# A change to a kernel

A Trainium2 kernel in raw Bass. Each change is traced through the code before it is run; then its result is given, and at the end why.

## The inputs

From the reference program:

~~~python
D_MODEL = 1024
BATCH = 1
SEQ = 1024
DEPTH = 1
DEC_BATCH = 8
DEC_SEQ = 8
PAST_LEN = 4096
PAGE_SIZE = 128
A_HEADS = 6
A_HEAD_DIM = 64
A_WIDTH = A_HEADS * A_HEAD_DIM
DECAY_LORA = 64
ICLR_LORA = 64
GATE_LORA = 128
A_COLS = 3 * A_WIDTH + DECAY_LORA + ICLR_LORA + GATE_LORA
B_HEADS = 6
B_NOPE_DIM = 64
B_ROPE_DIM = 32
B_V_DIM = 64
B_WIDTH = B_HEADS * B_V_DIM
KV_RANK = 256
ROPE_BASE = 10000.0
B_COLS = B_HEADS * (B_NOPE_DIM + B_ROPE_DIM) + KV_RANK + B_ROPE_DIM
Q_BLOCK = 128
C_GROUPS = 4
C_GROUP_DIM = 64
C_WIDTH = C_GROUPS * C_GROUP_DIM
POOL_WINDOWS = (2, 4, 8, 16)
POOL_PREFIX = 15
IN_COLS = A_COLS + B_COLS + C_WIDTH
D_FF = 2816
CONV_WIDTH = 3
NORM_EPS = 1e-6
GN_EPS = A_HEAD_DIM * 1e-5
kernel_name = 'hymba_rwkv7_mla_pool_convglu_step'
~~~

The reference program's inputs, by name, type and shape:

~~~text
x_prompt: float32 [1, 1024, 1024]
x_sample: float32 [8, 8, 1024]
cache_kv_latent: float32 [1, 320, 128, 256]
cache_k_rope: float32 [1, 320, 128, 32]
page_table: int32 [8, 32]
state_wkv: float32 [1, 8, 6, 64, 64]
state_shift: float32 [1, 8, 1408]
state_pool: float32 [1, 8, 15, 256]
state_conv: float32 [1, 8, 2, 2816]
norm_mix_g: float32 [1, 1024]
w_in: float32 [1, 1024, 2528]
mu_shift: float32 [1, 1408]
decay_w0: float32 [1, 384]
decay_w2: float32 [1, 64, 384]
iclr_a0: float32 [1, 384]
iclr_a2: float32 [1, 64, 384]
gate_g2: float32 [1, 128, 384]
k_k: float32 [1, 384]
k_a: float32 [1, 384]
r_k: float32 [1, 6, 64]
lnx_w: float32 [1, 384]
lnx_b: float32 [1, 384]
kv_norm_g: float32 [1, 256]
w_uk: float32 [1, 256, 6, 64]
w_uv: float32 [1, 256, 6, 64]
pool_w: float32 [1, 4, 64, 64]
pool_scale: float32 [1, 256]
w_out: float32 [1, 1024, 1024]
norm_ffn_g: float32 [1, 1024]
w_up: float32 [1, 1024, 5632]
conv_w: float32 [1, 3, 2816]
conv_b: float32 [1, 2816]
w_down: float32 [1, 2816, 1024]
norm_final_g: float32 [1024]
~~~

## The kernel

This version passes the check below. Parts that the changes do not touch are left out, as marked.

~~~python
from contextlib import ExitStack
import numpy as np
import concourse.bass as bass
from concourse import mybir
ALU = mybir.AluOpType
ACT = mybir.ActivationFunctionType
AX_X = mybir.AxisListType.X
F32 = mybir.dt.float32
F32R = mybir.dt.float32r
I32 = mybir.dt.int32
P = 128
D = 1024
KD = D // P
SEQ = 1024
# ... lines 15 to 17 left out
T = SEQ + NS
TT = (T + P - 1) // P
TPAD = TT * P
NPAGE = 32
# ... lines 22 to 29 left out
ROPE = 32
# ... lines 31 to 37 left out
SCALE = float(HD + ROPE) ** -0.5
# ... lines 39 to 42 left out
OUT_SHAPES = [(1, SEQ, D), (NB, TS, D), (1, 1, SEQ, RANK), (1, 1, SEQ, ROPE), (1, 1, H, HD, HD), (1, 1, A_COLS),
              (1, 1, PRE, CW), (1, 1, 2, DFF), (1, NB, TS, RANK), (1, NB, TS, ROPE), (1, NB, H, HD, HD),
# ... lines 45 to 56 left out
def constants():
# ... lines 58 to 67 left out
    for m in range(P):
        if m % ROPE < ROPE // 2:
            rot[m + ROPE // 2, m] = -1.0
        else:
            rot[m - ROPE // 2, m] = 1.0
    put("rot", rot)
    for tag, chunk, block in (("p", CHUNK, 16), ("s", TS, TS)):
        same = s // chunk == t // chunk
# ... lines 76 to 87 left out
    inv = (f(10000.0) ** (-np.arange(0, ROPE, 2, dtype=f) / f(ROPE))).astype(f)
# ... lines 89 to 99 left out
def build(nc, I, outs, upto="all"):
# ... lines 101 to 103 left out
    with ctx:
# ... lines 105 to 107 left out
        def sem(name):
            stage_sems.append(nc.alloc_semaphore(name))
            return stage_sems[-1]
# ... lines 111 to 154 left out
        at = [0]
# ... lines 156 to 173 left out
        def chain(eng, signal):
            count = [0]
            def link(ins):
                count[0] += 1
                ins.then_inc(signal, 1)
                eng.wait_ge(signal, count[0])
# ... lines 180 to 352 left out
        rp = cw.take(2 * T).rearrange("p (k t) -> p k t", k=2)
# ... lines 354 to 383 left out
        with nc.Block() as block:
# ... lines 385 to 412 left out
            def _(act):
                in_hi(act, 0)
                for i, (cols, (kind, j)) in enumerate(tiles):
# ... lines 416 to 427 left out
                    else:
                        dst = {"qn": qn, "rope": rp, "ckv": ckv}[kind][:, j]
# ... lines 430 to 580 left out
        with nc.Block() as block:
# ... lines 582 to 608 left out
            def _(pool):
                pool.wait_ge(s_cs, 16)
                nc.gpsimd.memset(krT_new, 0.0).then_inc(s_kn, 1)
                for j, (a, c) in enumerate(rope_jobs):
# ... lines 613 to 615 left out
                    nc.gpsimd.tensor_tensor(rp[0:m, a, t0:t0 + n], rp[0:m, a, t0:t0 + n], cs[0:m, 0, t0:t0 + n],
# ... lines 617 to 619 left out
                    nc.gpsimd.tensor_tensor(rp[0:m, a, t0:t0 + n], rp[0:m, a, t0:t0 + n], rot_sin[0:m, t0:t0 + n],
# ... lines 621 to 623 left out
                nc.gpsimd.tensor_copy(krT_new[64:96, :], rp[64:96, 1, SEQ:T])
# ... lines 625 to 627 left out
                for c, (t0, n) in enumerate(CH):
                    dve.wait_ge(c_rt, c + 1)
                    dve.reciprocal(rinv[:, t0:t0 + n], rinv[:, t0:t0 + n]).then_inc(c_ri, 1)
                    dve.wait_ge(c_ri, c + 1)
                    for k in range(2):
                        dve.scalar_tensor_tensor(out=ckv[:, k, t0:t0 + n], in0=ckv[:, k, t0:t0 + n],
                                                 scalar=vec("kv_norm_g", k), in1=rinv[:, t0:t0 + n],
                                                 op0=ALU.mult, op1=ALU.mult).then_inc(c_n, 1)
                for j, (a, c) in enumerate(rope_jobs):
                    t0, n = CH[c]
                    m = P if a == 0 else 96
                    dve.wait_ge(r_mm, j + 1)
                    if j >= 3:
                        dve.wait_ge(r_done, j - 2)
                    dve.tensor_tensor(rot_sin[0:m, t0:t0 + n], PS[3 + j % 3][0:m, 0:n], cs[0:m, 1, t0:t0 + n],
                                      ALU.mult).then_inc(r_sin, 1)
                dve.wait_ge(c_n, 6)
                dve.tensor_copy(ckvT_new, ckv[:, :, SEQ:T])
                for i in range(TT):
                    n = rows_of(i)
                    dve.wait_ge(n_t, i + 1)
                    if i >= 2:
                        dve.wait_ge(s_nat[i % 2], 32 * (i // 2))
                    dve.tensor_copy(nat[0:n, i % 2, :], PS[6 + i % 2][0:n, 0:288]).then_inc(n_cp, 1)
                    if i == TT - 1:
                        dve.tensor_copy(ckv_new, PS[6 + i % 2][0:n, 0:RANK]).then_inc(n_cp, 1)
            @block.tensor
            def _(pe):
                pe.wait_ge(c_sq, 1)
                for c, (t0, n) in enumerate(CH):
                    for k in range(2):
                        last = pe.matmul(PS[c][:, 0:n], ones, sqc[:, k, t0:t0 + n], start=(k == 0), stop=(k == 1))
                    last.then_inc(c_sum, 1)
                for j, (a, c) in enumerate(rope_jobs):
                    t0, n = CH[c]
                    m = P if a == 0 else 96
                    if j >= 3:
                        pe.wait_ge(r_sin, j - 2)
                    pe.matmul(PS[3 + j % 3][0:m, 0:n], C("rot")[0:m, 0:m], rp[0:m, a, t0:t0 + n], start=True,
                              stop=True).then_inc(r_mm, 1)
                pe.wait_ge(s_wk, 32)
                pe.wait_ge(c_n, 6)
                for i in range(8):
                    if i >= 2:
                        pe.wait_ge(v_cp, i - 1)
                    for k in range(2):
                        last = pe.matmul(PS[i % 2][:, 0:AW], ckv[:, k, i * P:(i + 1) * P], w_uv[:, k],
                                         start=(k == 0), stop=(k == 1))
                    last.then_inc(v_mm, 1)
                pe.wait_ge(r_done, 6)
                for i in range(TT):
                    n = rows_of(i)
                    if i >= 2:
                        pe.wait_ge(n_cp, i - 1)
                    for k in range(2):
                        pe.transpose(PS[6 + i % 2][0:n, k * P:(k + 1) * P], ckv[:, k, i * P:i * P + n], ident)
                    pe.transpose(PS[6 + i % 2][0:n, 256:288], rp[64:96, 1, i * P:i * P + n],
                                 ident[64:96, 64:96]).then_inc(n_t, 1)
        if upto == "latent":
            return
        NX = NB // 2
        HT = H * TS
        NG = NPAGE // 4
        NPT = NG + 1
        NL = 5
        EARLY = 2
        loads = [(x, g) for x in range(NX) for g in range(NG)]
        kslot = [res[:, i * 1024:(i + 1) * 1024] for i in range(6)]
        kslot += [wring[:, i * 1024:(i + 1) * 1024] for i in range(4)]
        krr = res[:, 6144:6144 + 2 * NL * P].rearrange("p (s c) -> p s c", s=2 * NL)
        pages = res[:, 7424:7680].bitcast(I32)
        newmask = res[:, 7680:7936].rearrange("p (x c) -> p x c", x=NX)
        kv_pages = I["cache_kv_latent"][0].rearrange("n (p r) c -> n p (r c)", r=4)
        kr_pages = I["cache_k_rope"][0].rearrange("n (p r) c -> n p (r c)", r=4)
        s_pg, s_nm = nc.alloc_semaphore("page_table_in"), nc.alloc_semaphore("tables_in")
        s_k = [[nc.alloc_semaphore(f"rows_in{f}{i}") for i in range(NL)] for f in range(2)]
        s_kx = [nc.alloc_semaphore(f"rope_rows_in{i}") for i in range(NL)]
        def step_of(j):
            return j // NG * NPT + j % NG
        def load_page(eng, f, j, q):
# ... lines 708 to 716 stand in the diff
                              ).then_inc(s_k[f][j % NL], 16)
                if f == 0 or q < 3:
                    eng.dma_start(krr[rows, slot, :], kr_pages[bass.ds(page, 1)].rearrange("a p c -> (a p) c")
                                  ).then_inc(s_k[f][j % NL], 16)
            if f == 0:
                page = load_page(eng, 1, j, 3)
                eng.dma_start(krr[96:P, slot + 1, :], kr_pages[bass.ds(page, 1)].rearrange("a p c -> (a p) c")
                              ).then_inc(s_kx[j % NL], 16)
        new_stage()
        cw = Carve(mla_end + 8 * AW)
        qcat = [cw.take(SEQ) for _ in range(4)]
        stat_a = cw.take(4 * 48).rearrange("p (a i) -> p a i", a=4)
        diag = [cw.take(P) for _ in range(2)]
        kcat = [spare[:, j * SEQ:(j + 1) * SEQ] for j in range(3)] + [kslot[4]]
        prob = [wring[:, j * SEQ:(j + 1) * SEQ] for j in range(2)] + [kslot[5]]
        probT = [wring[:, (4 + j) * 512:(5 + j) * 512] for j in range(4)]
        pairs = [(m, i) for m in range(3) for i in range(8)]
        NQ = len(pairs)
        units = [(q, b0) for q in range(NQ) for b0 in range(0, pairs[q][1] + 1, 4)]
        units_of = {q: [u for u, x in enumerate(units) if x[0] == q] for q in range(NQ)}
        ring, holder, banks_of, freed_by = [0], {}, {}, {}
        def take_banks(use, n):
            banks_of[use] = [(ring[0] + i) % 4 for i in range(n)]
            ring[0] += n
            freed_by[use] = [holder[b] for b in banks_of[use] if b in holder]
            for b in banks_of[use]:
                holder[b] = use
        def keys_before(q):
            if q == 0:
                return 0
            m, i = pairs[q]
            return m + 1 if i == 6 and m < 2 else None
        for q in range(NQ):
            if keys_before(q) is not None:
                take_banks(("keys", keys_before(q)), 2)
# ... lines 752 to 765 stand in the diff
        def copy_weights(eng_copy, eng, u, f):
            q, b0 = units[u]
            n = min(4, pairs[q][1] + 1 - b0) * P
            eng.wait_ge(p_t[f], u + 1)
# ... lines 770 to 780 stand in the diff
                    for f in range(2):
                        h = 2 * m + f
                        dst = qcat[2 * (m % 2) + f]
                        r = HD * f
                        sp.dma_start(dst[r:r + HD, :], qn[r:r + HD, m, 0:SEQ]).then_inc(s_q[m % 2], 16)
                        r = ROPE * (h % 4)
                        o = (64, 32)[f]
                        sp.dma_start(dst[o:o + ROPE, :], rp[r:r + ROPE, h // 4, 0:SEQ]).then_inc(s_q[m % 2], 16)
                    if m == 1:
                        sp.dma_start(newmask, I["c_newmask"].rearrange("q (x c) -> q x c", x=NX)).then_inc(s_nm, 16)
                        sp.wait_ge(s_pg, 16)
                        for j in range(EARLY):
# ... lines 793 to 805 stand in the diff
                        pool.wait_ge(p_rec, it + 1)
                        if q >= 1:
# ... lines 808 to 817 stand in the diff
                    for kind, x in freed_by[use]:
                        if kind == "keys":
                            pe.wait_ge(keys_cp, 4 * (x + 1))
                        else:
                            pe.wait_ge(p_exp, x + 1)
                def keys(m):
                    take(("keys", m))
                    for half, b in enumerate(banks_of["keys", m]):
                        for k in range(2):
                            for f in range(2):
                                h = 2 * m + f
                                last = pe.matmul(PS[b][HD * f:HD * f + HD, :], w_uk[:, k, h * HD:(h + 1) * HD],
                                                 ckv[:, k, 512 * half:512 * half + 512], start=(k == 0),
                                                 stop=(k == 1), skip_group_check=True)
                        last.then_inc(keys_mm, 1)
                def scores(it):
                    (m, i), f = pairs[it // 2], it % 2
# ... lines 835 to 841 stand in the diff
                    for half, b in enumerate(banks_of["item", it]):
                        n = min(512, w - 512 * half)
                        last = pe.matmul(PS[b][:, 0:n], qcat[j][head_rows(f), i * P:(i + 1) * P],
                                         kcat[j][head_rows(f), 512 * half:512 * half + n], start=True, stop=True)
                    last.then_inc(sc_mm, 1)
                def turn(u):
                    q, b0 = units[u]
                    for f in range(2):
                        it = 2 * q + f
                        pe.wait_ge(p_exp, it + 1)
                        if u >= 1:
                            pe.wait_ge(p_cp[f], u)
                        for b in range(min(4, pairs[q][1] + 1 - b0)):
                            last = pe.transpose(PS[4 + f][:, b * P:(b + 1) * P],
                                                prob[it % 3][:, (b0 + b) * P:(b0 + b + 1) * P], ident)
                        last.then_inc(p_t[f], 1)
                def values(u):
                    q, b0 = units[u]
                    m, i = pairs[q]
                    out = PS[6 + q % 2]
                    for f in range(2):
                        pe.wait_ge(p_cp[f], u + 1)
                    if b0 == 0 and q >= 2:
                        pe.wait_ge(o_cp, q - 1)
                    for b in range(b0, min(b0 + 4, i + 1)):
                        for f in range(2):
                            h = 2 * m + f
                            last = pe.matmul(out[HD * f:HD * f + HD, 0:P], vnat[:, b, h * HD:(h + 1) * HD],
                                             probT[2 * (u % 2) + f][:, (b - b0) * P:(b - b0 + 1) * P],
                                             start=(b == 0), stop=(b == i), skip_group_check=True)
                    if u == units_of[q][-1]:
                        pe.wait_ge(p_diag, 2 * q + 2)
                        for f in range(2):
                            last = pe.matmul(out[HD * f:HD * f + HD, P:2 * P], ones[:, 0:HD], diag[f], start=True,
                                             stop=True, skip_group_check=True)
                    last.then_inc(o_mm, 1)
                keys(0)
                scores(0)
                scores(1)
                for q in range(NQ):
                    if q + 1 < NQ:
                        if keys_before(q + 1) is not None:
                            keys(keys_before(q + 1))
                        scores(2 * q + 2)
                    for n, u in enumerate(units_of[q]):
                        turn(u)
                        if n == 0 and q + 1 < NQ:
                            scores(2 * q + 3)
                        if u >= 1:
                            values(u - 1)
                values(len(units) - 1)
            @block.vector
            def _(dve):
                def softmax_max(it):
                    (m, i), f = pairs[it // 2], it % 2
                    w = (i + 1) * P
                    bank = [PS[b] for b in banks_of["item", it]]
                    dve.wait_ge(sc_mm, it + 1)
                    own = bank[-1][:, (i % 4) * P:(i % 4) * P + P]
                    dve.tensor_tensor(own, own, C("causal"), ALU.add).then_inc(sc_masked, 1)
                    n_max = sum(1 + pairs[j // 2][1] // 4 for j in range(it))
                    if w > 512:
                        dve.tensor_reduce(stat_a[:, 0, it:it + 1], bank[0][:, :], AX_X, ALU.max).then_inc(sc_max, 1)
                    dve.wait_ge(sc_masked, it + 1)
                    a = 1 if w > 512 else 0
                    dve.tensor_reduce(stat_a[:, a, it:it + 1], bank[a][:, 0:w - 512 * a], AX_X,
                                      ALU.max).then_inc(sc_max, 1)
                    dve.wait_ge(sc_max, n_max + 1 + a)
                    if a:
                        ins = dve.tensor_scalar(stat_a[:, 0, it:it + 1], stat_a[:, 0, it:it + 1],
                                                stat_a[:, 1, it:it + 1], -SCALE, ALU.max, ALU.mult)
                    else:
                        ins = dve.tensor_scalar(stat_a[:, 0, it:it + 1], stat_a[:, 0, it:it + 1], -SCALE, None,
                                                ALU.mult)
                    ins.then_inc(sc_bias, 1)
                def recips(q):
                    two = slice(2 * q, 2 * q + 2)
                    dve.wait_ge(p_exp, 2 * q + 2)
                    src = stat_a[:, 2, two]
                    if pairs[q][1] >= 4:
                        dve.tensor_tensor(stat_a[:, 1, two], stat_a[:, 1, two], src, ALU.add).then_inc(p_sum, 1)
                        dve.wait_ge(p_sum, sum(1 for _, i in pairs[:q + 1] if i >= 4))
                        src = stat_a[:, 1, two]
                    dve.reciprocal(stat_a[:, 3, two], src).then_inc(p_rec, 2)
                def write_out(q):
                    m, i = pairs[q]
                    out = PS[6 + q % 2]
                    dve.wait_ge(o_mm, units_of[q][-1] + 1)
                    if q >= 1:
                        dve.wait_ge(o_cp, q)
                    dve.tensor_copy(spread, out[:, P:2 * P]).then_inc(o_sp, 1)
# ... lines 933 to 938 stand in the diff
                    if q + 1 < NQ:
                        softmax_max(2 * q + 2)
                    recips(q)
                    for n, u in enumerate(units_of[q]):
                        copy_weights(dve.tensor_copy, dve, u, 0)
                        if n == 0 and q + 1 < NQ:
                            softmax_max(2 * q + 3)
                    if q >= 1:
                        write_out(q - 1)
                write_out(NQ - 1)
            @block.scalar
            def _(act):
                def copy_keys(m):
                    for half, b in enumerate(banks_of["keys", m]):
                        act.wait_ge(keys_mm, 2 * m + half + 1)
                        for f in range(2):
                            rows = slice(HD * f, HD * f + HD)
                            nc.scalar.copy(kcat[2 * (m % 2) + f][rows, 512 * half:512 * half + 512],
                                           PS[b][rows, :]).then_inc(keys_cp, 1)
                def weights(it):
                    q = it // 2
                    w = (pairs[q][1] + 1) * P
                    act.wait_ge(sc_bias, it + 1)
                    if it >= 3:
                        act.wait_ge(p_t[(it - 3) % 2], units_of[(it - 3) // 2][-1] + 1)
                    for j, b in enumerate(banks_of["item", it]):
                        n = min(512, w - 512 * j)
                        ins = nc.scalar.activation(prob[it % 3][:, 512 * j:512 * j + n], PS[b][:, 0:n], ACT.Exp,
                                                   bias=stat_a[:, 0, it:it + 1], scale=SCALE,
                                                   accum_out=stat_a[:, 2 - j, it:it + 1])
                    ins.then_inc(p_exp, 1)
                copy_keys(0)
                weights(0)
                weights(1)
                for q in range(NQ):
                    if q + 1 < NQ:
                        if keys_before(q + 1) is not None:
                            copy_keys(keys_before(q + 1))
                        weights(2 * q + 2)
                    for n, u in enumerate(units_of[q]):
                        copy_weights(nc.scalar.copy, act, u, 1)
                        if n == 0 and q + 1 < NQ:
                            weights(2 * q + 3)
        if upto == "attn":
            return
        new_stage()
        QN = NX * P
        cw = Carve(WORK - 6 * QN)
        q_lat = cw.take(2 * QN).rearrange("p (k q) -> p k q", k=2)
        q_rope = cw.take(4 * QN).rearrange("p (r q) -> p r q", r=4)
        w_ukT = wring[:, 0:3 * RANK].rearrange("p (m c) -> p m c", m=3)
        s_q0, s_qr, wu_t, wu_cp, ql_mm = (sem("queries_cleared"), sem("rope_q_set"), sem("w_uk_turned"),
                                          sem("w_ukT_copied"), sem("q_lat_ready"))
        def by_half(ap, h):
            return ap.rearrange("p (x f c) -> p f x c", x=NX, f=2)[:, :, :, h * TS:(h + 1) * TS]
        def of_sample(ap):
            return ap.rearrange("p (f x t) -> p f x t", f=2, x=NX)
        with nc.Block() as block:
            @block.gpsimd
            def _(pool):
                nc.gpsimd.memset(q_rope[:, 2:4], 0.0).then_inc(s_q0, 1)
                nc.gpsimd.memset(q_lat, 0.0).then_inc(s_q0, 1)
            @block.tensor
            def _(pe):
                for m in range(3):
                    for k in range(2):
                        last = pe.transpose(PS[m][:, k * P:(k + 1) * P], w_uk[:, k, m * P:(m + 1) * P], ident)
                last.then_inc(wu_t, 1)
                pe.wait_ge(wu_cp, 3)
                for h in range(H):
                    r = HD * (h % 2)
                    for k in range(2):
                        last = pe.matmul(PS[4 + k + 2 * (h % 2)][:, (h // 2) * NS:(h // 2 + 1) * NS],
                                         w_ukT[r:r + HD, h // 2, k * P:(k + 1) * P],
                                         qn[r:r + HD, h // 2, SEQ:T], start=True, stop=True)
                last.then_inc(ql_mm, 1)
            def rope_queries(eng_copy, versions):
                for h in range(H):
                    r0 = ROPE * (h % 4)
                    for r in versions:
                        eng_copy(by_half(q_rope[ROPE * r:ROPE * (r + 1), r], h),
                                 of_sample(rp[r0:r0 + ROPE, h // 4, SEQ:T]))
# ... lines 1021 to 1057 left out
        NSTEP = len(steps)
# ... lines 1059 to 1068 left out
        with nc.Block() as block:
            def all_loads(eng, f):
                for j in range(EARLY, len(loads)):
                    if j >= NL:
                        eng.wait_ge(do_mm, step_of(j - NL) + 1)
                    load_rows(eng, j, f)
# ... lines 1075 to 1082 left out
            def _(pe):
# ... lines 1084 to 1097 left out
                def dscores(s):
# ... lines 1099 to 1103 left out
                    if g < NG:
                        j = x * NG + g
# ... lines 1106 to 1124 left out
                def turn_weights(s):
# ... lines 1126 to 1128 left out
                    if steps[s][1] < NG:
# ... lines 1130 to 1134 left out
                def dvalues(s, part_of):
# ... lines 1136 to 1141 left out
                    if g < NG:
                        j = x * NG + g
# ... lines 1144 to 1165 left out
                for s in range(NSTEP):
                    x, g = steps[s]
                    following = s + 1 < NSTEP and steps[s + 1][1] < NG and steps[s + 1]
# ... lines 1169 to 1172 left out
                    if following:
                        turn_keys(following[0] * NG + following[1], 0)
                    if s >= 1:
                        dvalues(s - 1, 0)
                    if following:
                        turn_keys(following[0] * NG + following[1], 1)
# ... lines 1179 to 1181 left out
                for half in range(2):
                    dvalues(NSTEP - 1, half)
# ... lines 1184 to 1194 left out
            def _(dve):
                def copy_keys(j, f):
                    dve.wait_ge(k_t, 2 * j + f + 1)
                    if j >= 2:
                        dve.wait_ge(ds_mm, step_of(j - 2) + 1)
                    dve.tensor_copy(keyT[:, j % 2, f, 0, :], PS[0][:, :]).then_inc(k_cpa, 1)
                def copy_weights(s):
# ... lines 1202 to 1204 left out
                    n, w = (P, 4 * P) if steps[s][1] < NG else (NS, P)
                    dve.tensor_copy(prT[0:n, s % 2, 0:w], PS[5][0:n, 0:w]).then_inc(dp_cp, 1)
                def softmax_max(s):
                    x, g = steps[s]
                    w = 512 if g < NG else NS
                    bank = PS[3 + s % 2]
                    dve.wait_ge(ds_mm, s + 1)
                    if g == NG:
# ... lines 1213 to 1227 left out
                    dve.wait_ge(j_max, 2 * x + 1)
                    dve.tensor_scalar(tot[:, x, 1:2], tot[:, x, 0:1], -SCALE, None, ALU.mult).then_inc(j_max, 1)
                def join_sum(x):
                    dve.wait_ge(j_w, x + 1)
                    dve.wait_ge(dp_exp, NPT * (x + 1))
                    dve.tensor_tensor(sums[:, x, :], sums[:, x, :], wts[:, x, :], ALU.mult).then_inc(j_sum, 1)
                    dve.wait_ge(j_sum, 3 * x + 1)
                    dve.tensor_reduce(tot[:, x, 2:3], sums[:, x, :], AX_X, ALU.add).then_inc(j_sum, 1)
                    dve.wait_ge(j_sum, 3 * x + 2)
                    dve.reciprocal(tot[:, x, 3:4], tot[:, x, 2:3]).then_inc(j_sum, 1)
                def join(x):
                    o = o_nat[:, x % 2, :]
                    dve.wait_ge(do_cp, NPT * (x + 1))
                    if x >= 2:
                        dve.wait_ge(j_t, x - 1)
                    for g in range(NPT):
                        w = wts[:, x, g:g + 1]
                        if g == 0:
                            dve.tensor_scalar(o, part[:, x % 2, g, :], w, None, ALU.mult).then_inc(j_acc, 1)
                        else:
                            dve.wait_ge(j_acc, NPT * x + g)
                            dve.scalar_tensor_tensor(out=o, in0=part[:, x % 2, g, :], scalar=w, in1=o,
                                                     op0=ALU.mult, op1=ALU.add).then_inc(j_acc, 1)
                    dve.wait_ge(j_acc, NPT * (x + 1))
                    dve.wait_ge(j_sum, 3 * x + 3)
                    dve.tensor_scalar(o, o, tot[:, x, 3:4], None, ALU.mult).then_inc(j_ready, 1)
                copy_keys(0, 0)
                copy_keys(0, 1)
                for s in range(NSTEP):
                    x, g = steps[s]
                    following = s + 1 < NSTEP and steps[s + 1][1] < NG and steps[s + 1]
                    softmax_max(s)
                    for half in range(2):
                        if following:
                            copy_keys(following[0] * NG + following[1], half)
                    copy_weights(s)
                    if s >= 1:
                        copy_part(s - 1)
                    if g == 1 and x >= 1:
                        join_max(x - 1)
                    if g == 3 and x >= 1:
                        join_sum(x - 1)
                        join(x - 1)
                copy_part(NSTEP - 1)
                join_max(NX - 1)
                join_sum(NX - 1)
                join(NX - 1)
                dve.wait_ge(y_mm, 1)
                for h in range(H):
                    r = HD * (h % 2)
                    dve.tensor_copy(mixT[r:r + HD, 3 + h // 2, SEQ:T],
                                    PS[h % 2][r:r + HD, (h // 2) * NS:(h // 2 + 1) * NS])
            @block.scalar
            def _(act):
                def copy_keys(j, f):
                    act.wait_ge(k_t, 2 * j + f + 1)
                    if j >= 2:
                        act.wait_ge(ds_mm, step_of(j - 2) + 1)
                    nc.scalar.copy(keyT[:, j % 2, f, 1, :], PS[1][:, :]).then_inc(k_cpb, 1)
                    nc.scalar.copy(krT[:, j % 2, f, :], PS[2][:, 0:P]).then_inc(k_cpb, 1)
                def exps(s):
                    x, g = steps[s]
                    w = 512 if g < NG else NS
                    act.wait_ge(ds_bias, s + 1)
                    if s >= 2:
                        act.wait_ge(dp_t, s - 1)
                    nc.scalar.activation(pr[:, s % 2, 0:w], PS[3 + s % 2][:, 0:w], ACT.Exp,
                                         bias=bias[:, x, g:g + 1], scale=SCALE,
                                         accum_out=sums[:, x, g:g + 1]).then_inc(dp_exp, 1)
                def join_weights(x):
                    act.wait_ge(j_max, 2 * x + 2)
                    nc.scalar.activation(wts[:, x, :], mx[:, x, :], ACT.Exp, bias=tot[:, x, 1:2],
                                         scale=SCALE).then_inc(j_w, 1)
                def copy_joined(x):
                    act.wait_ge(j_t, x + 1)
                    for k in range(2):
                        ins = nc.scalar.copy(q_lat[:, k, x * P:(x + 1) * P], PS[2][:, P + k * P:P + (k + 1) * P])
                    ins.then_inc(j_cp, 1)
                copy_keys(0, 0)
                copy_keys(0, 1)
# ... lines 1308 to 1319 stand in the diff
                copy_joined(NX - 1)
        if upto == "decode":
            return
        new_stage()
        cw = Carve()
        AR = cw.take(3 * TT * 2 * P).rearrange("p (m i w t) -> p m i w t", m=3, i=TT, w=2)
        loop_base = cw.at
        fresh, lg, cum, dec, icl, kkn, k2 = (cw.take(TPAD) for _ in range(7))
        w2 = wring[:, 0:AW]
        g2 = wring[:, AW:2 * AW]
        prod, di = wring[:, 768:768 + TPAD], wring[:, 768 + TPAD:768 + 2 * TPAD]
        nch = SEQ // CHUNK
        dc = piece(3 * (nch + NB)).rearrange("p (m c) -> p m c", m=3)
        tch = [(c * 384, 384) for c in range(3)]
        def tiles3(ap):
            return ap.rearrange("p (i t) -> p i t", t=P)
        (s_w2, s_hv, p_th, p_kk, pss_mm, p_rt, z_mm, p_tw, p_dve, p_ex, p_go, b_mm, b_cp) = (
            sem("lora_in"), sem("half_biases"), sem("lora_tanh"), sem("keys_squared"), sem("key_norms_summed"),
            sem("key_norms_root"), sem("lora_products"), sem("gates_tanh"),
            sem("operand_steps"), sem("decays_exp"), sem("operands_done"), sem("bonus_summed"),
            sem("bonus_written"))
        p_rn0, p_rr, p_prod, p_ch = (sem("key_norms_clamped"), sem("key_norms_inverse"), sem("bonus_product"),
                                     sem("operand_chain"))
        sq_tmp = [icl, kkn, k2]
        with nc.Block() as block:
            @block.sync
            def _(sp):
                sp.dma_start(w2[0:64], I["decay_w2"][0]).then_inc(s_w2, 16)
                sp.dma_start(w2[64:128], I["iclr_a2"][0]).then_inc(s_w2, 16)
                sp.dma_start(g2, I["gate_g2"][0]).then_inc(s_w2, 16)
                sp.dma_start(fresh, I["c_fresh"]).then_inc(s_w2, 16)
            @block.scalar
            def _(act):
                for m in range(3):
                    nc.scalar.activation(sq_tmp[m], sT[:, 3 + m], ACT.Square, scale=vec("k_k", m)).then_inc(p_kk, 1)
                for m in range(3):
                    act.wait_ge(p_rn0, 3 * m + 3)
                    nc.scalar.activation(AR[:, m, :, 0], AR[:, m, :, 0], ACT.Sqrt).then_inc(p_rt, 1)
                nc.scalar.activation(sT[0:64, 9], sT[0:64, 9], ACT.Tanh).then_inc(p_th, 1)
                act.wait_ge(s_hv, 1)
                for m in range(3):
                    if m >= 1:
                        act.wait_ge(p_go, m)
                    for w, dst in enumerate((lg, icl)):
                        for c, (t0, n) in enumerate(tch):
                            act.wait_ge(z_mm, 6 * m + 3 * w + c + 1)
                            nc.scalar.activation(dst[:, t0:t0 + n], PS[3 * w + c][:, 0:n], ACT.Tanh, scale=0.5,
                                                 bias=halves[:, 3 * w + m:3 * w + m + 1]).then_inc(p_tw, 1)
                    act.wait_ge(p_dve, 2 * m + 1)
                    nc.scalar.activation(dec, cum, ACT.Exp).then_inc(p_ex, 1)
                    nc.scalar.activation(di, cum, ACT.Exp, scale=-1.0).then_inc(p_ex, 1)
                    act.wait_ge(p_dve, 2 * m + 2)
                    nc.scalar.activation(lg, lg, ACT.Exp).then_inc(p_ex, 1)
            @block.tensor
            def _(pe):
                for m in range(3):
                    pe.wait_ge(p_kk, m + 1)
                    for c, (t0, n) in enumerate(tch):
                        g = 3 * m + c
                        if g >= 8:
                            pe.wait_ge(p_rn0, g - 7)
                        pe.matmul(PS[g % 8][:, 0:n], C("head_ones"), sq_tmp[m][:, t0:t0 + n], start=True,
                                  stop=True).then_inc(pss_mm, 1)
                pe.wait_ge(s_w2, 64)
                pe.wait_ge(p_th, 1)
                pe.wait_ge(p_rn0, 9)
                for m in range(3):
                    for w in range(2):
                        rows = slice(64 * w, 64 * w + 64)
                        for c, (t0, n) in enumerate(tch):
                            if m >= 1:
                                pe.wait_ge(p_tw, 6 * (m - 1) + 3 * w + c + 1)
                            pe.matmul(PS[3 * w + c][:, 0:n], w2[rows, m * P:(m + 1) * P], sT[rows, 9, t0:t0 + n],
                                      start=True, stop=True).then_inc(z_mm, 1)
                    pe.wait_ge(p_prod, m + 1)
                    for c, (t0, n) in enumerate(CH):
                        g = 3 * m + c
                        if g >= 2:
                            pe.wait_ge(b_cp, g - 1)
                        pe.matmul(PS[6 + g % 2][:, 0:n], C("head_ones"), prod[:, t0:t0 + n], start=True,
# ... lines 1400 to 1519 left out
        def taken(eng, n):
            if by_dve(n):
                eng.wait_ge(rw_dve, dve_before[n] + 1)
            else:
                eng.wait_ge(rw_act, act_before[n] + 1)
# ... lines 1525 to 1766 left out
        def s_taken(eng, q):
            if q < 18:
                eng.wait_ge(sm_act, q + 1)
            elif q < 30:
                eng.wait_ge(sm_dve, q - 17)
            else:
                eng.wait_ge(sm_act, q - 11)
        with nc.Block() as block:
            @block.sync
            def _(sp):
                for b in range(NB):
                    q, half = divmod(b, 2)
                    sp.dma_start(SL[64 * half:64 * half + 64, q // 2, q % 2].rearrange("p (h j) -> p h j", h=H),
                                 I["state_wkv"][0, b].rearrange("h i j -> i h j")).then_inc(s_sl, 16)
                sp.wait_ge(sm_act, 22)
                for b in range(NB):
                    q, half = divmod(b, 2)
                    sp.dma_start(wkv_s[0, b].rearrange("h i j -> i h j"),
                                 SL[64 * half:64 * half + 64, q // 2, q % 2].rearrange("p (h j) -> p h j", h=H)
# ... lines 1786 to 2373 left out
~~~

## The check

Each version is built for the chip and then run in the instruction-level simulator with its race detector on. The run must end, and the outputs must be finite and agree with the reference within bounds. A version can fail by a data race, a semaphore race, a deadlock, NaN or inf, wrong values, a read of memory that it has not written, or a refusal by the build. The simulator fills memory that was never written with NaN and refuses most reads of bytes that still belong to an earlier tile.

## Change 1, to the kernel above

~~~diff
--- before.py
+++ after.py
@@ -708,9 +708,9 @@
             x, g = loads[j]
             at_ = (x + NX * f) * NPAGE + 4 * g + q
             return eng.value_load(pages[0:1, at_:at_ + 1], min_val=0, max_val=NPOOL - 1)
-        def load_rows(eng, j, f):
+        def load_rows(eng, j, f, pages_of=range(4)):
             slot = 2 * (j % NL) + f
-            for q in range(4):
+            for q in pages_of:
                 page = load_page(eng, f, j, q)
                 rows = slice(32 * q, 32 * q + 32)
                 eng.dma_start(kslot[slot][rows], kv_pages[bass.ds(page, 1)].rearrange("a p c -> (a p) c")
@@ -752,14 +752,15 @@
             for f in range(2):
                 take_banks(("item", 2 * q + f), 1 + pairs[q][1] // 4)
         s_q, keys_mm, keys_cp, s_kr, sc_mm, sc_masked, sc_max, sc_bias, p_exp, p_sum, p_rec, p_diag, o_cp = (
-            [sem("queries_in0"), sem("queries_in1")], sem("keys_ready"), sem("keys_copied"), sem("rope_keys_set"),
+            [sem("queries_in0"), sem("queries_in1")], sem("keys_ready"), sem("keys_copied"),
+            [sem("rope_keys_set0"), sem("rope_keys_set1")],
             sem("scores_ready"), sem("scores_masked"), sem("scores_max"), sem("scores_bias"), sem("weights_ready"),
             sem("weight_sums_joined"), sem("weight_sums_recip"), sem("weight_sums_diagonal"),
             sem("attn_out_written"))
         p_t = [sem(f"weights_turned{f}") for f in range(2)]
         p_cp = [sem(f"weightsT_copied{f}") for f in range(2)]
         o_mm = sem("attn_out_ready")
-        s_z, o_sp = sem("odd_rows_cleared"), sem("sums_spread")
+        o_sp = sem("sums_spread")
         spread = spare[:, 3 * SEQ:3 * SEQ + P]
         def head_rows(f):
             return slice(0, 96) if f == 0 else slice(0, P)
@@ -770,11 +771,17 @@
             if u >= 2:
                 eng.wait_ge(o_mm, u - 1)
             eng_copy(probT[2 * (u % 2) + f][:, 0:n], PS[4 + f][:, 0:n]).then_inc(p_cp[f], 1)
+        def rope_keys(eng, pair):
+            eng.memset(qcat[2 * pair + 1][0:ROPE, :], 0.0)
+            eng.memset(kcat[2 * pair + 1][0:ROPE, :], 0.0)
+            for f in range(2):
+                o = (64, 32)[f]
+                ins = eng.tensor_copy(kcat[2 * pair + f][o:o + ROPE, :], rp[64:96, 1, 0:SEQ])
+            ins.then_inc(s_kr[pair], 1)
         with nc.Block() as block:
             @block.sync
             def _(sp):
                 sp.dma_start(pages[0:1, :], I["page_table"].rearrange("b n -> (b n)").unsqueeze(0)).then_inc(s_pg, 16)
-                sp.wait_ge(s_z, 1)
                 for m in range(3):
                     if m >= 2:
                         sp.wait_ge(sc_mm, 16 * (m - 1))
@@ -793,13 +800,8 @@
                             load_rows(sp, j, 0)
             @block.gpsimd
             def _(pool):
-                for j in (1, 3):
-                    nc.gpsimd.memset(qcat[j][0:ROPE, :], 0.0)
-                    ins = nc.gpsimd.memset(kcat[j][0:ROPE, :], 0.0)
-                ins.then_inc(s_z, 1)
-                for j in range(4):
-                    o = (64, 32)[j % 2]
-                    nc.gpsimd.tensor_copy(kcat[j][o:o + ROPE, :], rp[64:96, 1, 0:SEQ]).then_inc(s_kr, 1)
+                rope_keys(nc.gpsimd, 1)
+                pool.wait_ge(s_kr[1], 1)
                 for q in range(NQ):
                     for f in range(2):
                         it = 2 * q + f
@@ -808,10 +810,9 @@
                             pool.wait_ge(o_mm, units_of[q - 1][-1] + 1)
                         nc.gpsimd.tensor_scalar(diag[f], ident, stat_a[:, 3, it:it + 1], None, ALU.mult
                                                 ).then_inc(p_diag, 1)
-                    if q == 8:
+                    if 8 <= q < 8 + 4 * EARLY:
                         pool.wait_ge(s_pg, 16)
-                        for j in range(EARLY):
-                            load_rows(pool, j, 1)
+                        load_rows(pool, (q - 8) // 4, 1, [q % 4])
             @block.tensor
             def _(pe):
                 def take(use):
@@ -835,7 +836,8 @@
                     take(("item", it))
                     if i == 0 and f == 0:
                         pe.wait_ge(keys_cp, 4 * (m + 1))
-                        pe.wait_ge(s_kr, 4)
+                        if m < 2:
+                            pe.wait_ge(s_kr[m], 1)
                         pe.wait_ge(s_q[m % 2], 64 * (m // 2 + 1))
                     w = (i + 1) * P
                     j = 2 * (m % 2) + f
@@ -933,6 +935,7 @@
                     dve.wait_ge(o_sp, q + 1)
                     dve.tensor_tensor(mixT[:, 3 + m, i * P:(i + 1) * P], out[:, 0:P], spread, ALU.mult
                                       ).then_inc(o_cp, 1)
+                rope_keys(dve, 0)
                 softmax_max(0)
                 softmax_max(1)
                 for q in range(NQ):
@@ -1308,12 +1311,13 @@
                 for s in range(NSTEP):
                     x, g = steps[s]
                     following = s + 1 < NSTEP and steps[s + 1][1] < NG and steps[s + 1]
-                    exps(s)
                     if g == 6 and x >= 1:
                         copy_joined(x - 1)
-                    for half in range(2):
-                        if following:
-                            copy_keys(following[0] * NG + following[1], half)
+                    if following:
+                        copy_keys(following[0] * NG + following[1], 0)
+                    exps(s)
+                    if following:
+                        copy_keys(following[0] * NG + following[1], 1)
                     if g == 1 and x >= 1:
                         join_weights(x - 1)
                 join_weights(NX - 1)
~~~

### Trace

**1. The hunks.**
- H1: `load_rows` gains `pages_of=range(4)`; touches `kslot`, `krr`, `s_k`, `s_kx`.
- H2: `s_kr` becomes two semaphores.
- H3: `s_z` is removed.
- H4: new `rope_keys(eng, pair)`: memsets rows 0:32 of `qcat[2*pair+1]` and `kcat[2*pair+1]`, two copies of `rp[64:96, 1, 0:SEQ]` into `kcat`, one increment on the last; `sp.wait_ge(s_z, 1)` is removed.
- H5: GpSimd runs `rope_keys(nc.gpsimd, 1)`, then waits `s_kr[1] >= 1`.
- H6: GpSimd's early loads are spread, one page per q, q = 8..15.
- H7: `scores` waits `s_kr[m] >= 1` for m < 2.
- H8: VectorE runs `rope_keys(dve, 0)` first.
- H9: ScalarE's decode order becomes `copy_joined`, `copy_keys(.., 0)`, `exps(s)`, `copy_keys(.., 1)`.

**2. H3/H4: what did `s_z` order?** It held the sync queue's DMAs behind the memsets. Do those DMAs touch the memset rows?
- Odd `qcat` (f = 1): `qn` goes to rows `HD*1` = 64:128, the rope part to `o = 32`, rows 32:64. The memset covers rows 0:32. Disjoint.
- Even `qcat` (f = 0): rows 0:64 and 64:96; no memset.
- Early loads from the sync queue (f = 0): j = 0, 1 give slots 0 and 2. GpSimd (f = 1) uses slots 1 and 3. `kcat[3]` is `kslot[4]`, `prob[2]` is `kslot[5]`. Disjoint.
- `newmask` is `res[:, 7680:7936]`, `krr` is `res[:, 6144:7424]`, `pages` is 7424:7680; `kslot[4]` is 4096:5120.

The removed wait guards no shared byte.

**3. H4: writers of `kcat`.** For f = 0: ScalarE writes rows 0:64, the rope copy 64:96; `head_rows(0)` reads 0:96. For f = 1: memset 0:32, rope copy 32:64, ScalarE 64:128; `head_rows(1)` reads 0:128. Every row read has one writer, and no two writers overlap. Pair 0 covers `qcat[1]`, `kcat[0]`, `kcat[1]`; pair 1 covers `qcat[3]`, `kcat[2]`, `kcat[3]`. Together that is the old set j = 1, 3 and j = 0..3.

**4. H4/H8: does one increment cover four instructions on VectorE?** The reader is TensorE after `s_kr[0] >= 1`. The Trainium skill, "PSUM — Partial Sum Buffer", states that ScalarE, VectorE and GpSimd queues are strict FIFO and that an increment attached to an engine instruction fires at its completion. The four instructions write disjoint bytes and none reads another's output, so the stale same-engine read does not arise among them. On the in-order VectorE queue the memsets run before the copy that signals.

Legality: SBUF to SBUF, fp32, one input. Starts are 0, 64→64 and 64→32, each 32 partitions, all quadrant boundaries. The copy 64→32 moves partitions on VectorE; each operand takes its own start from dim 0, and the two-input quadrant rule needs two SBUF tensor inputs. The neighbour, `softmax_max(0)`, works on PSUM and `stat_a` after `sc_mm >= 1`, which follows `s_kr[0]`; no cycle, as `rope_keys` waits on nothing. `rp` was written in the previous block, under the same name.

**5. H5: the same on GpSimd.** The Trainium skill, "GPSIMD Engine Reference", warns that consecutive Pool instructions are no barrier between cores; the hazard is a Pool instruction reading what another core wrote. Here no Pool instruction reads the memset rows or the copied rows. Each core serves its share of the instructions in turn and completion needs all eight cores, so the last copy's increment follows each core's earlier shares. GpSimd reads `rp` while VectorE reads it: read against read in SBUF, at worst a port lock. `pool.wait_ge(s_kr[1], 1)` is met by its own single increment.

**6. H7: the waits.** `pairs` index q = 8m + i. m = 0 (it = 0): `s_kr[0] >= 1`, j = 0, 1. m = 1 (it = 16): `s_kr[1] >= 1`, j = 2, 3. m = 2 (it = 32): j = 0, 1 again; TensorE passed `s_kr[0]` at it = 0, and neither the zero rows nor the rope rows are rewritten. Each semaphore has one increment and waits for 1, so no wait is ambiguous. ScalarE's `copy_keys(1)` into `kcat[2]`, `kcat[3]` uses rows 0:64 and 64:128, apart from GpSimd's 64:96 and 0:64.

**7. H1/H6: page loads.** EARLY = 2, so q runs 8..15. q = 8: j = 0, page `8 % 4` = 0. q = 11: j = 0, page 3. q = 12: j = 1, page 0. q = 15: j = 1, page 3. All eight (j, page) pairs occur once, and NQ = 24 exceeds 15. With f = 1: pages 0..2 issue two DMAs, page 3 one, so `s_k[1][j]` reaches 7·16 = 112 as before; the `if f == 0` tail is skipped. The repeated `s_pg >= 16` wait is already met. `rows = slice(32*q, ...)` uses the page index inside `load_rows`. The default argument is an immutable range; `all_loads` is unaffected.

**8. H9: deadlock?** TensorE per step s, as printed: [lines left out], `turn_keys(j+1, 0)`, `dvalues(s-1, 0)`, `turn_keys(j+1, 1)`, [left out]. The bodies and waits of `dscores`, `turn_keys`, `turn_weights` and `dvalues` are left out. ScalarE now waits `k_t >= 2j+1` before `exps(s)`. A cycle needs `turn_keys(.., 0)` of step s to sit behind `dp_exp >= s+1`. The unchanged VectorE order is `softmax_max(s)`, both `copy_keys`, then `copy_weights(s)`; `exps(s)` needs `ds_bias >= s+1` from `softmax_max(s)`, which comes before VectorE's copies, and `dp_t >= s-1`, from step s-2. `copy_keys(.., 0)` also waits `ds_mm >= step_of(j-2)+1`: at s = 1, following j = 2, value 1; at s = 8 (g = 8, following x = 1, g = 0, j = 8), `step_of(6)+1` = 7. Both are earlier steps. The placement of `turn_weights(s)` is left out; no printed line puts it ahead of `turn_keys(.., 0)`.

**9. H9: `copy_joined` ahead of `exps(s)`.** At g = 6, x ≥ 1 (s = 15, 24, 33) it waits `j_t >= x`. VectorE's `join(x-1)` runs at g = 3 and needs `dp_exp >= 9x`, `j_w >= x` (from g = 1), both earlier on ScalarE. The point where TensorE increments `j_t` is left out; the printed lines show no dependence on `exps` at g = 6. The order `copy_joined`, then `copy_keys(.., 0)`, both reading `PS[2]`, is kept.

**10. H9: races and counts.** `k_cpb` still counts two per copy in (j, f) order, and `dp_exp` one per step. `exps(s)` reads `PS[3 + s%2]`, `bias` and writes `pr`, `sums`; the copies read `PS[1]`, `PS[2]` and write `keyT`, `krT`, `q_lat`. No shared bytes, and each keeps its own waits. `copy_joined` overwrites `q_lat` columns of x-1, whose scores ended before `j_t >= x`. `join_weights` stays after `exps`. If TensorE relied on `j_cp` or on the `k_cpb` increments of `copy_keys(.., 0)`, these now come earlier than `exps(s)`, with their own reads complete.

**11. Forecast.** No printed line yields a race, a miscount or an illegal operand. The riskiest new access is TensorE's read of the zero rows `qcat[3][0:32]` and `kcat[3][0:32]`, closed by `pe.wait_ge(s_kr[m], 1)` against the increment on the last instruction of `rope_keys`. The residual risk is a cycle through unprinted TensorE waits in the decode loop. The version should pass.

Verdict before the run: it passes the check (chance of passing: 77 in 100).

### Result

The version passed the check.

## Why change 1 passed

A near version failed with a data race:

~~~text
RaceCondition: Serialization hazard (Pool instruction with Q7 core 0 reading SBUF partitions 64-79 then Pool instruction with Q7 core 4 reading SBUF partitions 64-79): the earlier instruction is Pool instruction #31 and engine Pool is only synchronized with Pool instructions through #27 when the current instruction issues; two Q7 cores both reading, or both writing, the same 16 SBUF partitions at the same time can corrupt data and hang the Pool engine (seen on trn2 hardware). Make the Pool engine wait for the earlier instruction's completion before it issues the current one.
Earlier instruction:
[cut]
~~~

From that version to this one:

~~~diff
--- before.py
+++ after.py
@@ -802,4 +802,5 @@
             def _(pool):
                 rope_keys(nc.gpsimd, 1)
+                pool.wait_ge(s_kr[1], 1)
                 for q in range(NQ):
                     for f in range(2):
~~~

The tightest place is the GpSimd queue. `rope_keys(nc.gpsimd, 1)` ends with `tensor_copy(kcat[3][32:64, :], rp[64:96, 1, 0:SEQ])`. Q7 cores count from the operand's start partition, so core 0 reads partitions 64-79. The next Pool compute instruction, `tensor_scalar(diag[f], ident, stat_a[:, 3, it:it + 1], ...)`, starts at partition 0, where core 4 reads 64-79. That matches the message, which is cut and names neither instruction. The copies are the only reads in `rope_keys`, the added wait stands between them and this `tensor_scalar`, and the unsynchronized span #28 to #31 fits the four instructions of `rope_keys`, with the last copy as #31.

The rule comes from the message: two Q7 cores reading, or writing, the same 16 partitions at once can corrupt data and hang Pool on trn2, so Pool must wait for the earlier instruction's completion. `pool.wait_ge(s_kr[1], 1)` is that wait; without it the near version fails.

Before the change no such line was needed. TensorE waited `s_kr >= 4` before `scores(0)`, and `pool.wait_ge(p_rec, it + 1)` followed from it through `sc_mm`, `sc_bias` and `p_exp`. After the change TensorE first waits on `s_kr[1]` at it = 16, so `p_rec >= 1` no longer implies that Pool's copies are complete. The two copies inside `rope_keys` both start at 64, so the same core reads those partitions. The pass is a simulator result; the chip was not run.

The trace in hindsight. The pass was forecast without its real cause. Steps 2, 6 and 7 (disjoint rows, single-count waits, 7·16 = 112) recount correctly, but the deciding line went unexplained.

Step 5 is false in "the hazard is a Pool instruction reading what another core wrote": by the message, two cores both reading partitions 64-79 is also a hazard. It noted only that `pool.wait_ge(s_kr[1], 1)` is met, and never compared the last copy with the following `tensor_scalar`. Step 11 therefore named the wrong riskiest access.

Steps 8, 9 and 10 rested on left-out TensorE lines; the run settles, in the simulator, that the decode reorder neither deadlocks nor races. Step 4's VectorE copy from 64 to 32 built and ran.

To carry over. When a change loosens a cross-engine wait on a GpSimd instruction's semaphore, check whether that wait also ordered it before the next GpSimd instruction.
